# Two-layer modulated transformer encoder with attention, gated and plain MLPs

A Trainium2 kernel in Tile, and a series of changes to it. Each change is traced through the code, then its result is given.

The kernel computes a two-layer encoder: rotary attention and an MLP in layer 0, a spatially gated MLP and an MLP in layer 1, each with shift, scale and gate columns kept in the constant tile `mod`. Products with the weights split operands into `F32R` high and low parts and accumulate three products in PSUM. The columns of `mod` come from two sources among others: `Slabs`, stepped in the attention loop on the Pool and tensor engines, and `mods`, which pops `pending` and forms dot products on the vector engine with `cond[0]`. SBUF tiles share tagged slots ("t" 58, "x" 16, "w" 4, "s" 5, and a "c" tag in a pool that `cut` reopens). Data dependencies, slot releases and the `pin` calls order the engines.

## The inputs

The reference program's inputs, by name, type and shape:

~~~text
x: float32 [1, 1024, 1024]
c: float32 [1, 1024]
ada_w: float32 [2, 1024, 6144]
ada_b: float32 [2, 6144]
norm1_g: float32 [2, 1024]
norm2_g: float32 [2, 1024]
attn_w_qkv: float32 [1, 1024, 1536]
attn_q_norm_g: float32 [1, 64]
attn_k_norm_g: float32 [1, 64]
attn_w_o: float32 [1, 1024, 1024]
gmlp_w_in: float32 [1, 1024, 6144]
gmlp_b_in: float32 [1, 6144]
gmlp_ln_g: float32 [1, 3072]
gmlp_ln_b: float32 [1, 3072]
gmlp_w_s: float32 [1, 16, 128, 128]
gmlp_b_s: float32 [1, 16, 128]
gmlp_w_out: float32 [1, 3072, 1024]
mlp_w_in: float32 [2, 1024, 4096]
mlp_w_out: float32 [2, 4096, 1024]
~~~

## The kernel

This version passes the check below. Parts that the changes do not touch are left out, as marked.

~~~python
import math
from contextlib import ExitStack
import numpy as np
import concourse.bass as bass
import concourse.tile as tile
from concourse import mybir
from concourse._compat import with_exitstack
from concourse.masks import make_identity
F32 = mybir.dt.float32
F32R = mybir.dt.float32r
AF = mybir.ActivationFunctionType
ALU = mybir.AluOpType
AX = mybir.AxisListType
PSUM = bass.MemoryType.PSUM
P = 128
D = 1024
KT = 8
SEQ = 1024
HALF = 512
NH = 16
NKV = 4
HD = 64
EPS = 1e-6
CB = 512
INS = (
    "xT", "cond", "condc", "ada", "adan", "ada_b", "ng", "wqkv", "qkg", "wo", "wu", "wv", "bu", "bv",
    "lng", "lnb", "ws", "bs", "wgo", "wi", "wm", "rope", "sel",
)
@with_exitstack
def encoder_kernel(ctx: ExitStack, tc: tile.TileContext, t: dict, out: bass.AP):
    nc = tc.nc
    V, S, G, T = nc.vector, nc.scalar, nc.gpsimd, nc.tensor
    const = ctx.enter_context(tc.tile_pool(name="const", bufs=1))
    small = ctx.enter_context(tc.tile_pool(name="small", bufs=3))
    mem = ctx.enter_context(tc.tile_pool(name="mem", bufs=1))
    uid = [0]
    def nm(s):
        uid[0] += 1
        return f"{s}_{uid[0]}"
    def pin(ins):
        tc.keep_in_program_order(ins)
    def slot(dt=F32, shape=(P, 512)):
        return mem.tile(list(shape), dt, tag="t", name=nm("t"), bufs=SLOTS["t"])
    def xslot(dt=F32):
        return mem.tile([P, 512], dt, tag="x", name=nm("x"), bufs=SLOTS["x"])
    part = {}
    def cut(n):
        if part:
            part["es"].close()
        es = ExitStack()
        part.update(es=es, n=n, pool=es.enter_context(tc.tile_pool(name=nm("part"), bufs=1)))
    def cwide(dt=F32, shape=(1024,)):
        return part["pool"].tile([P] + list(shape), dt, tag="c", name=nm("c"), bufs=4)
    def cslot(dt=F32):
        return part["pool"].tile([P, 512], dt, tag="c", name=nm("c"), bufs=8)
    def wide(tag, dt=F32, shape=(1024,)):
        if tag == "c":
            return cwide(dt, shape)
        return mem.tile([P] + list(shape), dt, tag=tag, name=nm(tag), bufs=SLOTS[tag])
    def f32(ap):
        return ap.bitcast(F32)
    ident = const.tile([P, P], F32, name="ident")
    make_identity(nc, ident)
    identr = const.tile([P, P], F32R, name="identr")
    V.tensor_copy(identr, ident)
    ones = const.tile([P, P], F32, name="ones")
    V.memset(ones, 1.0)
    epst = const.tile([P, 1], F32, name="epst")
    V.memset(epst, EPS)
    kw = (KT, P)
    plan = [(("wo", m), kw) for m in (*range(KT), *range(WA))]
    issued = []
    def issue_w():
        key, shape = plan[len(issued)]
        raw = wide("w", F32, shape)
        src = t[key[0]]
        for i in key[1:]:
            src = src[i]
        nc.sync.dma_start(raw, src)
        hi = wide("s", F32R, shape)
        lo = wide("s", F32R, shape)
        S.copy(hi, raw)
        G.tensor_tensor(lo, raw, f32(hi), ALU.subtract)
        issued.append((key, hi, lo))
    used = [0]
    def load_w(*key):
        i = used[0]
        used[0] += 1
        while len(issued) < min(i + 1 + AHEAD, len(plan)):
            issue_w()
        k, hi, lo = issued[i]
        issued[i] = None
        assert k == key, (k, key)
        return hi, lo
    mod = const.tile([P, 2, 6, KT], F32, name="mod")
    adab = const.tile([P, 2, 6, KT], F32, name="adab")
    condc = const.tile([P, KT], F32, name="condc")
    ng = const.tile([P, 2, 2, KT], F32, name="ng")
    amod = const.tile([P, 2, 2, KT], F32, name="amod")
    cond = []
    def mod_load(layer, j, k, tag="w", late=True):
        raw = wide(tag)
        ld = nc.sync.dma_start(raw, t["ada"][layer, j * KT + k])
        if tag == "w" and late:
            pin(ld)
        acc = mod[:, layer, j, k : k + 1]
        ins = V.scalar_tensor_tensor(raw, raw, 1.0, cond[0], ALU.mult, ALU.mult, accum_out=acc)
        if late:
            pin(ins)
        V.tensor_tensor(acc, acc, adab[:, layer, j, k : k + 1], ALU.add)
    def mod_scale(layer, which, k):
        V.scalar_tensor_tensor(amod[:, layer, which, k : k + 1], mod[:, layer, 3 * which + 1, k : k + 1],
                               1.0, ng[:, layer, which, k : k + 1], ALU.add, ALU.mult)
    pending = [(1, j, k) for j in (3, 5) for k in range(KT)]
    class Slabs:
        def __init__(self, groups):
            self.load = [(g, dt) for g in groups for dt in range(KT)]
            self.work = list(self.load)
            self.raw, self.acc, self.ends, self.n = {}, {}, [], 0
        def ahead(self, n):
            while self.load and len(self.raw) < n:
                g, dt = self.load.pop(0)
                self.raw[(g, dt)] = wide("w")
                nc.sync.dma_start(self.raw[(g, dt)], t["adan"][g[0], g[1], dt])
        def step(self, bank):
            self.n += 1
            if self.ends and self.n >= self.ends[0][0]:
                self.end(self.ends.pop(0)[1], bank)
            if not self.work:
                return
            self.ahead(3)
            g, dt = self.work.pop(0)
            raw = self.raw.pop((g, dt))
            if dt == 0:
                self.acc[g] = wide("s")
                pin(G.tensor_scalar(self.acc[g], raw, condc[:, 0:1], None, ALU.mult))
            else:
                pin(G.tensor_scalar(raw, raw, condc[:, dt : dt + 1], None, ALU.mult))
                pin(G.tensor_tensor(self.acc[g], self.acc[g], raw, ALU.add))
            if dt == KT - 1:
                self.ends.append((self.n + 2, g))
        def end(self, g, bank):
            layer, j = g
            acc = self.acc.pop(g)
            ps = bank("am")[:, :KT]
            for k in range(KT):
                pin(T.matmul(ps[:, k : k + 1], acc[:, k * P : (k + 1) * P], ones[:, 0:1], start=True, stop=True))
            V.tensor_tensor(mod[:, layer, j], ps, adab[:, layer, j], ALU.add)
            if j in (1, 4):
                which = j // 3
                V.scalar_tensor_tensor(amod[:, layer, which], mod[:, layer, j], 1.0, ng[:, layer, which],
                                       ALU.add, ALU.mult)
    slabs = Slabs([(0, 2), (0, 4), (0, 3), (0, 5), (1, 1), (1, 0), (1, 2), (1, 4)])
    def mods(n, tag="w"):
        for _ in range(min(n, len(pending))):
            layer, j, k = pending.pop(0)
            mod_load(layer, j, k, tag)
            if j in (1, 4):
                mod_scale(layer, j // 3, k)
    def rsqrt_small(ms, n):
        sd = small.tile([P, n], F32, tag="sd", name=nm("sd"))
        S.activation(sd, ms, AF.Sqrt)
        y = small.tile([P, n], F32, tag="y", name=nm("y"))
        V.reciprocal(y, sd)
        e = small.tile([P, n], F32, tag="e", name=nm("e"))
        V.tensor_tensor(e, y, y, ALU.mult)
        V.tensor_tensor(e, e, ms, ALU.mult)
        V.tensor_scalar(e, e, -0.5, 1.5, ALU.mult, ALU.add)
        r = small.tile([P, n], F32, tag="r", name=nm("r"))
        V.tensor_tensor(r, y, e, ALU.mult)
        return r
    class SquareSum:
        def __init__(self):
            self.acc = None
        def add(self, xk, eng=V):
            sq = slot()
            S.activation(sq, xk, AF.Square)
            if self.acc is None:
                self.acc = sq
            else:
                eng.tensor_tensor(self.acc, self.acc, sq, ALU.add)
    def norm_rstd(sqs, bank):
        return norm_rb(norm_ss(sqs, bank), bank)
    def norm_ss(sqs, bank):
# ... lines 185 to 188 left out
        ms = small.tile([P, 4], F32, tag="ms", name=nm("ms"))
# ... lines 190 to 194 left out
        return dg
    def norm_rb(dg, bank):
        ps = bank("rb")
        T.matmul(ps, ones, dg, start=True, stop=True)
        rb = slot()
        S.copy(rb, ps)
        return rb
    def norm_u(xk, layer, which, k, rb):
        u = slot()
        V.scalar_tensor_tensor(u, xk, amod[:, layer, which, k : k + 1], rb, ALU.mult, ALU.mult)
        return u
    def norm_hl(u, layer, which, k):
        sh = mod[:, layer, 3 * which, k : k + 1]
        hi = slot(F32R)
# ... lines 209 to 211 left out
        return hi, lo
    def norm_apply(xt, layer, which, rb):
        us, hs = [], []
        for k in range(KT + 1):
# ... lines 216 to 219 left out
        return hs
    def split(src, eng=None):
        hi, lo = slot(F32R), slot(F32R)
        S.copy(hi, src)
        (eng or V).tensor_tensor(lo, src, f32(hi), ALU.subtract)
        return hi, lo
    def norm_h(xk, layer, which, k, rb, eng):
        u = slot()
        eng.tensor_tensor(u, xk, rb, ALU.mult)
        S.activation(u, u, AF.Identity, scale=amod[:, layer, which, k : k + 1],
                     bias=mod[:, layer, 3 * which, k : k + 1])
        return u
    def forms_a(xt, layer, which, rb):
        f = {"raw": {}}
        def step(k):
            if k < KT:
                f["raw"][k] = norm_h(xt[k], layer, which, k, rb, G if k in NA else V)
            if k:
                f[("1" if k < 5 else "2", (k - 1) % 4)] = split(f["raw"][k - 1])
        f["todo"] = [lambda k=k: step(k) for k in range(KT + 1)]
        return f
    def more(f, n=1, left=0):
        while f["todo"] and (n > 0 or (left is not None and len(f["todo"]) > left)):
            f["todo"].pop(0)()
            n -= 1
    def forms_b(f, xt, layer, which, rb, order):
        raw = f.pop("raw")
        src = {q: [None] * 4 for q in "345678"}
# ... lines 248 to 268 left out
        return [lambda kt=kt: forms(kt) for kt in range(4)] + [lambda q=q: later(q) for q in order]
    def winograd(wsrc, npair, f, sink, first=0, hook=None):
        kept = min(first, 2)
        loads = [2 * p for p in range(kept)] + [2 * p + 1 for p in range(kept)]
        loads += list(range(2 * kept, 2 * npair))
        raws = {}
        passing = {}
        def load():
            if loads:
                m = loads.pop(0)
# ... lines 279 to 321 left out
        def run(q, p):
            hi, lo = sf.pop((q, p))
            ps = (bank_y if q in "257" else bank_x)("w" + q)
            for kt in range(4):
                th, tl = f[(q, kt)]
                a = slice(kt * P, (kt + 1) * P)
                T.matmul(ps, hi[:, a], th, start=kt == 0, stop=False)
                T.matmul(ps, hi[:, a], tl, start=False, stop=False)
                T.matmul(ps, lo[:, a], th, start=False, stop=kt == 3)
            if q == "1":
                c1[p] = cslot()
                S.copy(c1[p], ps)
            elif q == "2":
                c = cslot()
                V.tensor_tensor(c, ps, c1[p], ALU.add)
                sink(c, 2 * p, 0)
            elif q == "6":
                V.tensor_tensor(c1[p], ps, c1[p], ALU.add)
            elif q == "5":
                c3[p] = cslot()
                V.tensor_tensor(c3[p], ps, c1[p], ALU.add)
            elif q == "4":
                V.tensor_tensor(c1[p], ps, c1[p], ALU.add)
            elif q == "7":
                c = c1.pop(p)
                V.tensor_tensor(c, ps, c, ALU.add)
                sink(c, 2 * p + 1, 0)
                c = cslot()
                V.tensor_tensor(c, ps, c3[p], ALU.add)
                sink(c, 2 * p + 1, 1)
            elif q == "3":
                c = c3.pop(p)
                V.tensor_tensor(c, ps, c, ALU.add)
                sink(c, 2 * p, 1)
# ... lines 356 to 370 left out
    def load_x(hf, k):
        x_ = xslot()
        nc.sync.dma_start(x_, t["xT"][k * P : (k + 1) * P, hf * HALF : (hf + 1) * HALF])
        return x_
    p_x = ctx.enter_context(tc.tile_pool(name="p_x", bufs=4, space=PSUM))
    def bank_x(s, shape=(P, 512), dt=F32):
        return p_x.tile(list(shape), dt, tag="mm", name=nm(s))
    def bank_y(s, shape=(P, 512), dt=F32):
        return p_y.tile(list(shape), dt, tag="mm", name=nm(s))
    rowsum = const.tile([P, 8, NH], F32, name="rowsum")
    es_a = ctx.enter_context(ExitStack())
    ps_s = es_a.enter_context(tc.tile_pool(name="ps_s", bufs=2, space=PSUM))
    def bank_s(s, shape=(P, 512), dt=F32):
        return ps_s.tile([P, SEQ], dt, tag="s", name=nm(s))[: shape[0], : shape[1]]
# ... lines 385 to 388 left out
    if True:
        wq = {}
        def qkv_w(cb, kp, eng, keep=False):
            raw = wide("c", F32, (2, CB))
            nc.sync.dma_start(raw, t["wqkv"][cb, kp])
            for i in range(2):
                if not keep:
                    hi, lo = slot(F32R), slot(F32R)
                else:
                    hl = wide("s" if kp < 2 else "w", F32R)
                    hi, lo = hl[:, :CB], hl[:, CB:]
                S.copy(hi, raw[:, i])
                eng.tensor_tensor(lo, raw[:, i], f32(hi), ALU.subtract)
                wq[(cb, 2 * kp + i)] = (hi, lo)
        def qkv_mm(cb, kp, ps, hp):
            for i in range(2):
                k = 2 * kp + i
                wh, wl = wq[(cb, k)]
                for j in range(4):
                    hh = hp[k][0][:, j * P : (j + 1) * P]
                    hl = hp[k][1][:, j * P : (j + 1) * P]
                    T.matmul(ps[j], hh, wh, start=k == 0, stop=False)
                    T.matmul(ps[j], hh, wl, start=False, stop=False)
                    T.matmul(ps[j], hl, wh, start=False, stop=k == KT - 1)
        def banks(y):
            if not y:
                return [bank_x("qkv") for _ in range(4)]
            r = []
            for _ in range(2):
                b = ps_s.tile([P, SEQ], F32, tag="s", name=nm("qkv"))
                r += [b[:, :512], b[:, 512:]]
            return r
        def k_copies(ps):
            raws = []
            for jj in range(2):
                raw = slot()
                for i in range(2):
                    S.copy(raw[:, i * 256 : (i + 1) * 256], ps[2 * jj + i][:, :256])
                raws.append(raw)
            return raws
        def q_copies(ps):
            raws = []
            for j in range(4):
                raw = slot()
                S.copy(raw, ps[j])
                raws.append(raw)
            return raws
        def values(hf, ps):
            for j in range(4):
                v_ = slot(F32R)
                vv = v_.rearrange("p (g s d) -> p g s d", g=NKV, s=2)
                pv = ps[j][:, 256:].rearrange("p (g d) -> p g d", g=NKV)
                S.copy(vv[:, :, 0], pv)
                pin(V.tensor_tensor(vv[:, :, 1], pv, f32(vv[:, :, 0]), ALU.subtract))
                vt[hf * 4 + j] = v_
        def heads(ap, nt=1):
            return ap.rearrange("p (t h d) -> p t h d", t=nt, d=HD)
        def qk_sums(src):
            ss = small.tile([P, len(src), 8], F32, tag="qss", name=nm("qss"))
# ... lines 448 to 467 left out
        def q_sums(src):
            return qk_rstd(qk_sums(src))
# ... lines 470 to 472 left out
        def q_rope(hf, cb, src, r, js):
            for j in js:
                d = qk_rope(src[j], 0, hf * 4 + j)
                qk_scale(d, r, j)
                qn[(hf * 4 + j, cb - 1)] = d
        def k_rows(hf, src):
            kd = [qk_rope(src[j], 1, hf * 4 + 2 * j, 2) for j in range(2)]
            r = qk_rstd(qk_sums(src))
            for j in range(2):
                qk_scale(kd[j], r, j)
            return kd
        def k_split(kd):
            kk = []
            for j in range(4):
                kh, kl = slot(F32R), slot(F32R)
                src = heads(kd[j // 2], 2)[:, j % 2].unsqueeze(2).broadcast_to([P, NKV, 2, HD])
                hv = kh.rearrange("p (g s d) -> p g s d", g=NKV, s=2)
                S.copy(hv, src)
                V.tensor_tensor(kl.rearrange("p (g s d) -> p g s d", g=NKV, s=2), src, f32(hv), ALU.subtract)
                kk.append((kh, kl))
            return kk
        def kstacks(hf, kk, bank):
            for g in range(NKV):
                for s in range(2):
                    pt = bank("kt", dt=F32R)
                    for j in range(4):
                        T.transpose(pt[:, j * P : (j + 1) * P], kk[j][s][:, g * P : (g + 1) * P], identr)
                    d_ = xslot(F32R)
                    S.copy(d_, f32(pt))
                    kst[(g, hf, s)] = d_
        row = wide("c")
        nc.sync.dma_start(row[0:1, :], t["cond"])
        S.activation(row[0:1, :], row[0:1, :], AF.Silu)
        nc.sync.dma_start(condc, t["condc"])
        S.activation(condc, condc, AF.Silu)
        xs = [load_x(0, k) for k in range(KT)]
        cond[:] = [wide("s")]
        for i in range(2):
            ps = bank_x("cb")
            T.matmul(ps, ones[0:1, :], row[0:1, i * 512 : (i + 1) * 512], start=True, stop=True)
            S.copy(cond[0][:, i * 512 : (i + 1) * 512], ps)
        sq0, sq1 = SquareSum(), SquareSum()
        for k in range(KT):
            sq0.add(xs[k])
        for l in range(2):
            nc.sync.dma_start(adab[:, l], t["ada_b"][l])
            nc.sync.dma_start(ng[:, l], t["ng"][l])
        rb = norm_rstd(sq0, bank_x)
        hs = []
        def first_h(kp):
            us = []
# ... lines 524 to 528 left out
            for k in (2 * kp, 2 * kp + 1):
                us.append(norm_u(xs[k], 0, 0, k, rb))
            for i in range(2):
                hs.append(norm_hl(us[i], 0, 0, 2 * kp + i))
        rt = []
        def tables():
            cs = [slot(), slot()]
            nc.sync.dma_start(cs[0], t["rope"][0])
            nc.sync.dma_start(cs[1], t["rope"][1])
            gb = wide("c")
            for i in range(2):
                for s in range(2):
                    nc.sync.dma_start(gb[:, (2 * i + s) * HD : (2 * i + s + 1) * HD],
                                      t["qkg"][i, s : s + 1].broadcast_to([P, HD]))
            for i in range(2):
                row = []
                for s in range(2):
                    r_ = slot()
                    g_ = gb[:, (2 * i + s) * HD : (2 * i + s + 1) * HD]
                    V.scalar_tensor_tensor(
                        r_.rearrange("p (a d) -> p a d", d=HD),
                        cs[s].rearrange("p (a d) -> p a d", d=HD),
                        0.125 if i == 0 else 1.0,
                        g_.unsqueeze(1).broadcast_to([P, 8, HD]), ALU.mult, ALU.mult)
                    row.append(r_)
                rt.append(row)
        pk, pq = banks(True), banks(False)
        for cb, kp in ((0, 0), (0, 1), (1, 0), (0, 2), (1, 1), (0, 3), (1, 2), (1, 3)):
            if cb == 0:
                first_h(kp)
            qkv_w(cb, kp, V if cb else G, cb == 0)
            if (cb, kp) == (1, 2):
                rk = k_copies(pk)
                values(0, pk)
                tables()
                qkv_w(2, 0, G)
            if (cb, kp) == (1, 3):
                kd = k_rows(0, rk)
            qkv_mm(cb, kp, pq if cb else pk, hs)
        xs1 = [load_x(1, k) for k in range(KT)]
        ps = banks(True)
        kk = k_split(kd)
        qkv_w(2, 1, G)
        qkv_mm(2, 0, ps, hs)
        r1 = q_copies(pq)
        rr = q_sums(r1)
        qkv_w(2, 2, G)
        qkv_mm(2, 1, ps, hs)
        q_rope(0, 1, r1, rr, (0, 1))
        for k in range(KT):
            sq1.add(xs1[k])
        qkv_w(2, 3, G)
        qkv_mm(2, 2, ps, hs)
        rb1 = norm_rstd(sq1, bank_x)
        q_rope(0, 1, r1, rr, (2, 3))
        kstacks(0, kk, bank_x)
        hs1 = norm_apply(xs1, 0, 0, rb1)
        qkv_mm(2, 3, ps, hs)
        pk = banks(False)
        qkv_mm(0, 0, pk, hs1)
        qkv_mm(0, 1, pk, hs1)
        rr = q_sums(ps)
        qkv_mm(0, 2, pk, hs1)
        q_rope(0, 2, ps, rr, (0, 1, 2, 3))
        qkv_mm(0, 3, pk, hs1)
        rk = k_copies(pk)
        values(1, pk)
        pq = banks(True)
        qkv_w(2, 0, V, True)
        qkv_mm(1, 0, pq, hs1)
        kd = k_rows(1, rk)
        qkv_w(2, 1, V, True)
        qkv_mm(1, 1, pq, hs1)
        kk = k_split(kd)
        qkv_mm(1, 2, pq, hs1)
        qkv_w(2, 2, V, True)
        kstacks(1, kk, bank_x)
        qkv_mm(1, 3, pq, hs1)
        qkv_w(2, 3, V, True)
        r1 = q_copies(pq)
        ps = banks(False)
        qkv_mm(2, 0, ps, hs1)
        rr = q_sums(r1)
        qkv_mm(2, 1, ps, hs1)
        q_rope(1, 1, r1, rr, (0, 1))
    x = [[None] * KT, [None] * KT]
    on = {}
    sel = []
    ot = {}
    rT = {}
    def load_sel():
        for i in range(2):
            raw, s_ = slot(F32, (32, 512)), slot(F32R, (32, 512))
            nc.sync.dma_start(raw, t["sel"][:, i * 512 : (i + 1) * 512])
            V.tensor_copy(s_, raw)
            sel.append(s_)
    def wo_sums(hf):
        ri = small.tile([P, 4, NH], F32, tag="ri", name=nm("ri"), bufs=1)
        V.reciprocal(ri, rowsum[:, 4 * hf : 4 * hf + 4])
        rs = small.tile([P, 4, 2, NH], F32R, tag="rs", name=nm("rs"), bufs=1)
        V.tensor_copy(rs[:, :, 0], ri)
        V.tensor_tensor(rs[:, :, 1], ri, f32(rs[:, :, 0]), ALU.subtract)
        pt = bank_x("rt", (32, 512), F32R)
        for j in range(4):
            T.transpose(pt[:, j * P : (j + 1) * P], rs[:, j].rearrange("p s h -> p (s h)"), identr)
        rT[hf] = slot(F32R, (32, 512))
        S.copy(rT[hf], f32(pt))
    def wo_prep(hf, dt):
        pb = bank_x("bc")
        T.matmul(pb, sel[dt // 4][:, (dt % 4) * P : (dt % 4 + 1) * P], rT[hf], start=True, stop=True)
        o_ = ot.pop((dt, hf))
        V.tensor_tensor(o_, o_, pb, ALU.mult)
        hi, lo = slot(F32R), slot(F32R)
        S.copy(hi, o_)
        (G, V)[hf].tensor_tensor(lo, o_, f32(hi), ALU.subtract)
        on[(dt, hf)] = (hi, lo)
    def wo_mm(m, halves, bank):
        wh, wl = load_w("wo", m)
        ps = {hf: bank("wo") for hf in halves}
# ... lines 648 to 657 left out
    with ExitStack() as es:
        def q_stage(qq, g):
            qh = []
            for j in range(2):
                q_ = qn[(2 * qq + j, g // 2)]
                src = q_[:, (g % 2) * 256 : (g % 2) * 256 + 256].rearrange("p (h d) -> p h d", h=4)
                d_ = slot(F32R)
                dv = d_.rearrange("p (h s d) -> p h s d", h=4, s=2)
                G.tensor_copy(dv[:, :, 0], src)
                G.tensor_tensor(dv[:, :, 1], src, f32(dv[:, :, 0]), ALU.subtract)
                qh.append(d_)
            return qh
        def q_trans(qh, hp, qst, bank=bank_x):
            pt = bank("qt", dt=F32R)
            for h in range(2):
                for j in range(2):
                    pin(T.transpose(pt[:, (2 * h + j) * P : (2 * h + j + 1) * P],
                                    qh[j][:, (2 * hp + h) * P : (2 * hp + h + 1) * P], identr))
            d_ = slot(F32R)
            pin(S.copy(d_, f32(pt)))
            qst.append(d_)
        class Unit:
            pass
        def s_stage(u, j):
            ps = ps_s.tile([P, SEQ], F32, tag="s", name=nm("s"))
            lhs = u.qst[u.h4 // 2][:, ((u.h4 % 2) * 2 + j) * P : ((u.h4 % 2) * 2 + j + 1) * P]
            for sh in range(2):
                for s in range(2):
                    pin(T.matmul(ps[:, sh * 512 : (sh + 1) * 512], lhs, kst[(u.g, sh, s)],
                                 start=s == 0, stop=s == 1))
            mx = small.tile([P, 1], F32, tag="mx", name=nm("mx"))
            pin(V.tensor_reduce(mx, ps, AX.X, ALU.max, negate=True))
            u.s.append((ps, mx))
        def e_stage(u, j):
            ps, mx = u.s[j]
            p_ = wide("c")
            pin(S.activation(p_, ps, AF.Exp, bias=mx,
                             accum_out=rowsum[:, 2 * u.qq + j, u.head : u.head + 1]))
            u.p.append(p_)
# ... lines 697 to 710 left out
        def v_stage(u, sp):
# ... lines 712 to 714 left out
            for s in range(2):
                st = 2 * sp + s
                for part, src in ((0, hi), (1, lo)):
                    pin(T.matmul(u.po, vt[st][:, u.g * P : (u.g + 1) * P], src[:, s * 256 : (s + 1) * 256],
                                 start=st == 0 and part == 0, stop=st == 7 and part == 1))
            if sp < 3:
                return
            dt, hf = u.head // 2, u.qq // 2
            if (dt, hf) not in ot:
                ot[(dt, hf)] = slot()
            a = (u.head % 2) * 64
            b = 64 - a
            dst = ot[(dt, hf)][a : a + 64, (u.qq % 2) * 256 : (u.qq % 2) * 256 + 256]
            pin(S.copy(dst, u.po[b : b + 64]))
            src = slot()[a : a + 64, :256]
            pin(S.copy(src, u.po[a : a + 64]))
            u.fin = (dst, src)
        def f_stage(u, _):
            dst, src = u.fin
            pin(G.tensor_tensor(dst, src, dst, ALU.add))
        stages = dict(s=s_stage, e=e_stage, t=t_stage, h=h_stage, v=v_stage, f=f_stage)
        units = []
        for qq in range(4):
            for g in range(NKV):
                for h4 in range(4):
                    u = Unit()
                    u.qq, u.g, u.h4, u.head = qq, g, h4, 4 * g + h4
                    u.s, u.p, u.t, u.pt = [], [], [], []
                    units.append(u)
        nu = len(units)
        qh = q_stage(0, 0)
        nxt = []
        qkv_mm(2, 2, ps, hs1)
        q_trans(qh, 0, nxt, bank_s)
        q_trans(qh, 1, nxt, bank_s)
        q_rope(1, 1, r1, rr, (2, 3))
        units[0].qst = nxt
        s_stage(units[0], 0)
        e_stage(units[0], 0)
        qkv_mm(2, 3, ps, hs1)
        s_stage(units[0], 1)
        e_stage(units[0], 1)
        r2 = q_copies(ps)
        rr2 = []
        deferred.append(lambda: rr2.append(q_sums(r2)))
        for j in range(4):
            deferred.append(lambda j=j: q_rope(1, 2, r2, rr2[0], (j,)))
        del hs, hs1, xs, xs1, rb, rb1, ps, pk, pq, rk, kk, kd, sq0, sq1, wq, r1
        for i in range(nu + 2):
            u0 = units[i] if i < nu else None
            u1 = units[i - 1] if 0 < i <= nu else None
            u2 = units[i - 2] if i > 1 else None
            if u0:
                if i % 4 == 0:
                    qst, nxt = nxt, []
                u0.qst = qst
            for op in ORDER.split():
                f, w, j = op[0], int(op[1]), int(op[2])
                if f == "m":
                    if deferred:
                        deferred.pop(0)()
                    elif WO_AT <= i < WO_AT + 10:
                        if i == WO_AT:
                            load_sel()
                        elif i == WO_AT + 1:
                            wo_sums(0)
                        else:
                            wo_prep(0, i - WO_AT - 2)
                    elif i >= nu:
                        mods(1)
                    slabs.step(bank_x)
                elif f == "q":
                    if i % 4 == 1 and w == 0 and i + 3 < nu:
                        qh = q_stage(units[i + 3].qq, units[i + 3].g)
                    if i % 4 > 1 and w == 1 and i + 2 < nu:
                        q_trans(qh, i % 4 - 2, nxt)
                else:
                    u = (u0, u1, u2)[w]
                    if u and (i or f not in "se"):
                        stages[f](u, j)
            if i == nu - 1:
                x[0] = [load_x(0, k) for k in range(KT)]
            if i == nu:
                wo_mm(0, (0,), bank_x)
        del qn, kst, vt
    es_a.close()
    p_y = ctx.enter_context(tc.tile_pool(name="p_y", bufs=4, space=PSUM))
    class Out:
        def __init__(self, wsrc, forms, nblk, gate):
            self.wsrc, self.forms, self.nblk, self.gate = wsrc, forms, nblk, gate
            self.n = 28 * nblk
            self.w, self.raw, self.f, self.sf, self.acc = {}, {}, {}, {}, {}
            self.last2 = last2 = (nblk - 2, nblk - 1)
            self.units = [(b, q, p) for b in range(nblk - 2) for q in "1264753" for p in range(4)]
            self.units += [(b, q, p) for b in last2 for q in "12647" for p in range(4)]
            self.units += [(b, q, p) for q in "53" for p in range(4) for b in last2]
            todo = []
            def at(i, fn, *args):
                todo.append((max(i, -OUT_PRE), len(todo), fn, args))
            for i, (b, q, p) in enumerate(self.units):
                if q == "1":
                    at(i - LO - LW, self.load_w, b, "11", p)
                elif q == "2":
                    at(i - LO - (LW if b else LW2), self.load_w, b, "22", p)
                    if p % 2 == 0:
                        at(i - LO - LW, self.load_w2, b, "12", p // 2)
                        at(i - LO - (LW if b else LW2), self.load_w2, b, "21", p // 2)
            tiles = []
            for i in range(0, self.n - 16, 4):
                tiles += [(i + kt, self.units[i][:2] + (kt,)) for kt in range(4)]
            for i in (self.n - 16, self.n - 8):
                tiles += [(i + 4 * j + kt - FM, (b, self.units[i][1], kt)) for j, b in enumerate(last2) for kt in range(4)]
            for i, k in tiles:
                at(i - FS - FA, self.load_f, k)
            for i, k in tiles:
                at(i - FS, self.split_f, k)
            for i in range(self.n):
                at(i - LO, self.prep, i)
            self.todo = sorted(todo, key=lambda e: e[:2])
        def ahead(self, i):
            while self.todo and self.todo[0][0] <= i:
                _, _, fn, args = self.todo.pop(0)
                fn(*args)
# ... lines 838 to 850 left out
        def split_f(self, k):
            self.f[k] = split(self.raw.pop(k))
        def prep(self, i):
# ... lines 854 to 867 left out
            V.tensor_tensor(lo, src, f32(hi), ALU.subtract)
        def run(self, hook=None, done=None):
            for i in range(self.n):
                self.ahead(i)
                b, q, p = self.units[i]
                hi, lo = self.sf.pop(i)
                two = q in "53" and b in self.last2
                begin, end = not two or b == self.last2[0], not two or b == self.last2[1]
                if begin:
                    ps = (bank_x, bank_y)[(i // 2 if two else i) % 2]("out")
                for kt in range(4):
                    th, tl = self.f[(b, q, kt)]
                    a = slice(kt * P, (kt + 1) * P)
                    T.matmul(ps, hi[:, a], th, start=begin and kt == 0, stop=False)
                    T.matmul(ps, hi[:, a], tl, start=False, stop=False)
                    T.matmul(ps, lo[:, a], th, start=False, stop=end and kt == 3)
                j = i - self.n + 16
                if 0 <= j < 8:
                    self.add(1, j % 2, j // 2, self.acc[("67"[j % 2], j // 2)])
                if end:
                    self.take(i, b, q, p, ps, done)
                if hook:
                    hook(i)
        def add(self, hf, j, p, v):
            m = 2 * p + j
            V.scalar_tensor_tensor(x[hf][m], v, self.gate[:, m : m + 1], x[hf][m], ALU.mult, ALU.add)
        def take(self, i, b, q, p, ps, done):
            acc = self.acc
            def add(hf, j, v):
                self.add(hf, j, p, v)
# ... lines 898 to 931 left out
    OUT_FORMS = "1234567"
    dram = ctx.enter_context(tc.tile_pool(name="dram", bufs=1, space=bass.MemoryType.DRAM))
# ... lines 934 to 942 left out
    def early(q):
        return {(0, 0): "1", (1, 0): "2", (1, 1): "3"}.get(q)
    def forms_dram(n):
        return [{q: dram.tile([P, 512], F32, name=nm("hf")) for q in OUT_FORMS} for _ in range(n)]
    def mlp(layer, f, sqB, done, hook):
# ... lines 948 to 952 left out
        def sink(c, m, hf):
# ... lines 954 to 958 left out
            if q:
                nc.scalar.dma_start(hidden[p][q], c)
                if q == "1" and p < FIRST:
                    del quad[(m, hf)]
                elif q == "2" and p < FIRST:
                    quad[(m - 1, 0)] = slot()
                    nc.sync.dma_start(quad[(m - 1, 0)], hidden[p]["1"])
# ... lines 966 to 970 left out
        def at(i):
            more(f, RW, None)
            if i == HB:
                rest.append(norm_ss(sqB, bank_y))
            elif i == HB + 1:
                rest[:] = forms_b(f, x[1], layer, 1, norm_rb(rest[0], bank_y), "5473")
            elif i > HB and rest:
                rest.pop(0)()
            if stores and i % 7 > 0 and i % 7 != 6:
                stores.pop(0)()
            out_.ahead(i - n)
        winograd(lambda m: t["wi"][layer, m], 16, f, sink, FIRST, at)
        while stores:
            stores.pop(0)()
        def at_out(i):
            if i == CUT:
                cut(4)
            if hook and i >= out_.n - 16:
                hook(i - out_.n + 16)
        out_.run(at_out, done)
    wo_sums(1)
    for m in range(1, WA):
        if m == 1:
            x[1] = [load_x(1, k) for k in range(KT)]
        for dt in PREP[m - 1] if m < 4 else ():
            wo_prep(1, dt)
        wo_mm(m, (0,), bank_y)
        mods(WOM[m])
    for m in range(WA, KT):
        wo_mm(m, (0, 1), bank_y)
        mods(WOM[m])
    for m in range(WA):
        wo_mm(m, (1,), bank_y)
        if m == 0:
            fA = norm_ss(sqA, bank_x)
        elif m == 1:
            fA = forms_a(x[0], 0, 1, norm_rb(fA, bank_x))
        if m:
            more(fA, RQ, None)
    cond.clear()
    bu = const.tile([P, 24], F32, name="bu")
    lng = const.tile([P, 24], F32, name="lng")
    lnb = const.tile([P, 24], F32, name="lnb")
    nc.sync.dma_start(bu, t["bu"])
    nc.sync.dma_start(lng, t["lng"])
    nc.sync.dma_start(lnb, t["lnb"])
    sq = {0: SquareSum(), 1: SquareSum()}
    fg = []
    def add_sq(hf, m):
        sq[hf].add(x[hf][m], V if hf else G)
    def norm_hook(layer, which, bank):
        dg = []
        def hook(m):
            if m == HK:
                dg.append(norm_ss(sq[0], bank))
                sq[0] = SquareSum()
            elif m == HK + 2:
                fg.append(forms_a(x[0], layer, which, norm_rb(dg[0], bank)))
                more(fg[-1], 1, None)
            elif m > HK + 2:
                more(fg[-1], (m % 2) if m < 12 else RO, None)
# ... lines 1032 to 1042 left out
    xd = [[dram.tile([P, 512], F32, name=nm("xd")) for _ in range(KT)] for _ in range(2)]
    vd = [[dram.tile([2, P, 2, 256], F32, name=nm("vd")) for _ in range(4)] for _ in range(6)]
    st = small.tile([P, 8, 6, 6], F32, tag="st", name="st", bufs=1)
# ... lines 1046 to 1048 left out
    def wino_v(f, hook):
        raws = {}
        def load(p, i, half):
            odd = p % 2
            for kp in (2 * half, 2 * half + 1):
# ... lines 1054 to 1164 left out
    def gmlp(f, sqB, done, hook):
# ... lines 1166 to 1180 left out
        mv = small.tile([P, 8, 2], F32, tag="mv", name=nm("mv"), bufs=1)
        for j in range(8):
            V.bn_aggr(mv[:, j], st[:, j].rearrange("p a b -> p (a b)"))
        ms = small.tile([P, 8], F32, tag="ms", name=nm("ms"))
        V.tensor_scalar(ms, mv[:, :, 1], EPS, None, ALU.add)
        r = rsqrt_small(ms, 8)
        nmr = small.tile([P, 8], F32, tag="nmr", name=nm("nmr"))
# ... lines 1188 to 1229 left out
        def at(i, fn, *args):
            steps.append((i, len(steps), fn, args))
# ... lines 1232 to 1244 left out
        def upto(i):
            while steps and steps[0][0] <= i:
                _, _, fn, args = steps.pop(0)
                fn(*args)
        n = 12 * 7
        def at_u(i):
            upto(i)
            if stores:
                stores.pop(0)()
            out_.ahead(i - n)
        upto(-1)
        winograd(lambda m: t["wu"][m], 12, f, sink, 0, at_u)
        upto(n + 9)
        while stores:
            stores.pop(0)()
        def load_xs(hf, odd):
            for k in range(odd, KT, 2):
                x[hf][k] = xslot()
                nc.sync.dma_start(x[hf][k], xd[hf][k])
        load_xs(0, 0)
        XL = {2: (0, 1), 6: (1, 0), 10: (1, 1)}
        def at_out(i):
            if i == CUT:
                cut(4)
            if i in XL:
                load_xs(*XL[i])
            if i >= out_.n - 16:
                hook(i - out_.n + 16)
        out_.run(at_out, done)
    sqB = sq[1]
    sq[1] = SquareSum()
    gmlp(fg[0], sqB, add_sq, norm_hook(1, 1, bank_y))
    def store(hf, m):
        nc.sync.dma_start(out[m * P : (m + 1) * P, hf * HALF : (hf + 1) * HALF], x[hf][m])
    mlp(1, fg[1], sq[1], store, None)
    part["es"].close()
SLOTS = {"t": 58, "x": 16, "w": 4, "s": 5}
AHEAD = 1
LA = 3
LAV = 3
SD = 9
TA = 3
FIRST = 6
OUT_PRE = 6
FS = 5
FA = 3
LO = 3
FM = 4
TG = ((0, 0), (1, 0), (1, 1), (0, 1))
CUT = 8
LW = 5
IG = 30
SW = 3
WA = 6
LW2 = 2
HK = 1
HB = 2
HBV = 2
WO_AT = 53
RO = 1
RQ = 3
RW = 2
NA = (7,)
NB = ((3, 7), (3, 7))
WOM = (0, 2, 2, 2, 2, 2, 2, 2)
PREP = ((0, 1, 2), (3, 4, 5), (6, 7))
ORDER = "s00 v20 t10 q10 h10 t11 e00 s01 h11 t12 h12 v21 t13 e01 h13 v22 v23 q00 f20 m00"
def _pack(inp):
    a = {k: np.ascontiguousarray(v) for k, v in inp.items()}
    t = {}
    t["xT"] = a["x"][0].T
    t["cond"] = a["c"]
    t["condc"] = a["c"][0].reshape(KT, P).T
    t["ada"] = a["ada_w"].transpose(0, 2, 1).reshape(2, 48, P, D)
    t["adan"] = a["ada_w"].reshape(2, KT, P, 6, D).transpose(0, 3, 1, 2, 4)
    t["ada_b"] = a["ada_b"].reshape(2, 6, KT, P).transpose(0, 3, 1, 2)
    t["ng"] = np.stack([a["norm1_g"], a["norm2_g"]], 1).reshape(2, 2, KT, P).transpose(0, 3, 1, 2)
    perm = np.concatenate([np.arange(0, HD, 2), np.arange(1, HD, 2)])
    hp = (np.arange(20)[:, None] * HD + perm[None]).reshape(-1)
    w = a["attn_w_qkv"][0]
    wq, wk, wv = w[:, hp[:1024]], w[:, hp[1024:1280]], w[:, 1280:]
    w = np.concatenate([wk, wv, wq], 1)
    t["wqkv"] = w.reshape(4, 2, P, 3, CB).transpose(3, 0, 2, 1, 4)
    sw = np.concatenate([perm[32:], perm[:32]])
    gq, gk = a["attn_q_norm_g"][0], a["attn_k_norm_g"][0]
    t["qkg"] = np.stack([np.stack([gq[perm], gq[sw]]), np.stack([gk[perm], gk[sw]])])
    t["wo"] = a["attn_w_o"][0].reshape(KT, P, KT, P).transpose(2, 1, 0, 3)
    gw = a["gmlp_w_in"][0]
    t["wu"] = gw[:, :3072].reshape(KT, P, 24, P).transpose(2, 1, 0, 3)
    t["wv"] = gw[:, 3072:].reshape(4, 2, P, 6, CB).transpose(3, 0, 2, 1, 4)
    t["bu"] = a["gmlp_b_in"][0, :3072].reshape(24, P).T
    t["bv"] = a["gmlp_b_in"][:, 3072:]
    t["lng"] = a["gmlp_ln_g"][0].reshape(24, P).T
    t["lnb"] = a["gmlp_ln_b"][0].reshape(24, P).T
    t["ws"] = a["gmlp_w_s"][0].transpose(2, 0, 1).reshape(P, 2048)
    t["bs"] = a["gmlp_b_s"].reshape(1, 2048)
    t["wgo"] = a["gmlp_w_out"][0].reshape(3, 4, 2, P, 2, 2, 2, P).transpose(0, 6, 2, 4, 3, 5, 1, 7).reshape(
        3, 2, 2, 2, P, 2, CB)
    t["wi"] = a["mlp_w_in"].reshape(2, KT, P, 32, P).transpose(0, 3, 2, 1, 4)
    t["wm"] = a["mlp_w_out"].reshape(2, 4, 4, 2, P, 2, 2, 2, P).transpose(0, 1, 7, 3, 5, 4, 6, 2, 8).reshape(
        2, 4, 2, 2, 2, P, 2, CB)
    pos = np.arange(SEQ)
# ... lines 1347 to 1360 left out
def kernel(**inputs):
# ... lines 1362 to 1366 left out
    for k, v in t.items():
        arrays[f"in_{k}_dram"] = v
        aps[k] = nc.dram_tensor(f"in_{k}_dram", v.shape, mybir.dt.from_np(v.dtype), kind="ExternalInput").ap()
    out = nc.dram_tensor("out_0_dram", (D, SEQ), F32, kind="ExternalOutput").ap()
# ... lines 1371 to 1376 left out
~~~

## The check

Each version is built for the chip and then run in the instruction-level simulator with its race detector on. The run must end, and the outputs must be finite and agree with the reference within bounds. A version can fail by a data race (a PSUM bank conflict among them), a semaphore race, a deadlock, NaN or inf, wrong values, a read of memory that it has not written, or a refusal by the build. The simulator fills memory that was never written with NaN and refuses most reads of bytes that still belong to an earlier tile. Tile gives a tile its slot at its first write; tiles of one tag take their slots in the order in which the code first writes them, while other ready work may be reordered; a deadlock over slots is found when the kernel is built.

## Change 1, to the kernel above

~~~diff
--- before.py
+++ after.py
@@ -98,6 +98,11 @@
     ng = const.tile([P, 2, 2, KT], F32, name="ng")
     amod = const.tile([P, 2, 2, KT], F32, name="amod")
     cond = []
+    def load_cond(tile_):
+        cond[:] = [tile_]
+        nc.sync.dma_start(tile_, t["cond"].broadcast_to([P, D]))
+    def silu_cond():
+        pin(S.activation(cond[0], cond[0], AF.Silu))
     def mod_load(layer, j, k, tag="w", late=True):
         raw = wide(tag)
         ld = nc.sync.dma_start(raw, t["ada"][layer, j * KT + k])
@@ -111,7 +116,8 @@
     def mod_scale(layer, which, k):
         V.scalar_tensor_tensor(amod[:, layer, which, k : k + 1], mod[:, layer, 3 * which + 1, k : k + 1],
                                1.0, ng[:, layer, which, k : k + 1], ALU.add, ALU.mult)
-    pending = [(1, j, k) for j in (3, 5) for k in range(KT)]
+    pending = [(0, j, k) for j in (2, 4, 3, 5) for k in range(KT)]
+    pending += [(1, j, k) for j in (3, 5) for k in range(KT)]
     class Slabs:
         def __init__(self, groups):
             self.load = [(g, dt) for g in groups for dt in range(KT)]
~~~

This change defines two unused helpers, `load_cond` and `silu_cond`, and puts 32 layer-0 entries ahead of the 16 layer-1 entries in `pending`, with every `mods` call left as it was. Two things are to be checked: whether `mod[:, 1, 3]` and `mod[:, 1, 5]` are written before they are read, and whether the `mod` columns that both `mod_load` and `Slabs.end` write hold the right values for their readers.

`mods(1)` is reached at `i` 64 and 65, since `nu` is 64, and `WOM[m]` is 2 for each `m` from 1 to 7. That is 2 + 14 = 16 pops from a list of 48 entries, and they take `(0, 2, k)` and `(0, 4, k)`. Both layer-1 groups stay at the tail. `cond.clear()` then empties the list that `mod_load` indexes as `cond[0]`, and `slabs` lists neither `(1, 3)` nor `(1, 5)`. Later `norm_hook(1, 1, bank_y)` builds `forms_a`, whose `norm_h` passes `bias=mod[:, layer, 3 * which, k : k + 1]`. With layer 1 and `which` 1 this is `mod[:, 1, 3, k]`, a column that was left unwritten.

`Slabs.end` fills group `(0, 2)` at step 10 and `(0, 4)` at step 18, both before `i` 64. `mod_load` afterwards writes the same dot product through `accum_out` and adds `adab` within one call, so a reader finds a finished sum from either writer. The shared columns hold; the read of `mod` in layer 1 does not.

Verdict: it reads memory that it has not written, or goes out of bounds.

Result: the version read memory that it had not written, or went out of bounds.

~~~text
RuntimeError: Attempt to read data for sbuf tensor mod_75 (id: 10) accessed memory that's uninitialized
~~~

## Change 2, to the kernel above

~~~diff
--- before.py
+++ after.py
@@ -1306,8 +1306,9 @@
 RW = 2
 NA = (7,)
 NB = ((3, 7), (3, 7))
-WOM = (0, 2, 2, 2, 2, 2, 2, 2)
+WOM = (0, 2, 1, 1, 2, 3, 4, 1)
 PREP = ((0, 1, 2), (3, 4, 5), (6, 7))
+QM = (1, 0, 0, 1, 0, 1, 3, 2, 4, 3, 0, 1)
 ORDER = "s00 v20 t10 q10 h10 t11 e00 s01 h11 t12 h12 v21 t13 e01 h13 v22 v23 q00 f20 m00"
 def _pack(inp):
     a = {k: np.ascontiguousarray(v) for k, v in inp.items()}
@@ -1315,8 +1316,8 @@
     t["xT"] = a["x"][0].T
     t["cond"] = a["c"]
     t["condc"] = a["c"][0].reshape(KT, P).T
+    t["adan"] = a["ada_w"].reshape(2, KT, P, 6, D).transpose(0, 3, 1, 2, 4)
     t["ada"] = a["ada_w"].transpose(0, 2, 1).reshape(2, 48, P, D)
-    t["adan"] = a["ada_w"].reshape(2, KT, P, 6, D).transpose(0, 3, 1, 2, 4)
     t["ada_b"] = a["ada_b"].reshape(2, 6, KT, P).transpose(0, 3, 1, 2)
     t["ng"] = np.stack([a["norm1_g"], a["norm2_g"]], 1).reshape(2, 2, KT, P).transpose(0, 3, 1, 2)
     perm = np.concatenate([np.arange(0, HD, 2), np.arange(1, HD, 2)])
~~~

This change redistributes the counts in `WOM`, adds a tuple `QM` that nothing reads, and moves the `adan` entry ahead of `ada` in `_pack`. Two things are to be checked: whether the `mods` calls still empty `pending` before `cond.clear()`, and whether the pinned `mod_load` transfers and the `load_w` tiles can share the four "w" slots in the new order without a cycle of waits.

`pending` holds 16 entries, eight each for `(1, 3)` and `(1, 5)`. The loop calls `mods(1)` at `i` 64 and 65. `range(1, WA)` with `WA` 6 adds 2 + 1 + 1 + 2 + 3 = 9, and `range(WA, KT)` adds 4 + 1 = 5. The sum is 16, so the last entry is popped at `m` 7, ahead of the third `wo_mm` loop and of `cond.clear()`. `adan` is looked up by its key, so its place in `_pack` carries no meaning.

`WOM[1]` keeps its value, so the order first differs after `wo_mm` at `m` 2, when all slab steps are over. From there a "w" tile of `mod_load` has its last access in the pinned `V.scalar_tensor_tensor` of the same call, and one of `issue_w` in the `G.tensor_tensor` of the same call. In code order one of four slots is open at a time. The "s" tag needs `cond[0]` plus two weight pairs under `AHEAD` 1, which is five of five, and the slots of a new pair wait only for matmuls of an earlier `wo_mm`. Each of these waits points backwards, so no cycle forms.

Verdict: it passes the check.

Result: the version passed the check.

## Change 3, on top of change 2

This one passes the check and is taken as given; a later change starts from it.

~~~diff
--- before.py
+++ after.py
@@ -98,6 +98,11 @@
     ng = const.tile([P, 2, 2, KT], F32, name="ng")
     amod = const.tile([P, 2, 2, KT], F32, name="amod")
     cond = []
+    def load_cond(tile_):
+        cond[:] = [tile_]
+        nc.sync.dma_start(tile_, t["cond"].broadcast_to([P, D]))
+    def silu_cond():
+        pin(S.activation(cond[0], cond[0], AF.Silu))
     def mod_load(layer, j, k, tag="w", late=True):
         raw = wide(tag)
         ld = nc.sync.dma_start(raw, t["ada"][layer, j * KT + k])
@@ -111,7 +116,8 @@
     def mod_scale(layer, which, k):
         V.scalar_tensor_tensor(amod[:, layer, which, k : k + 1], mod[:, layer, 3 * which + 1, k : k + 1],
                                1.0, ng[:, layer, which, k : k + 1], ALU.add, ALU.mult)
-    pending = [(1, j, k) for j in (3, 5) for k in range(KT)]
+    pending = [(0, j, k) for j in (2, 4, 3, 5) for k in range(KT)]
+    pending += [(1, j, k) for j in (3, 5) for k in range(KT)]
     class Slabs:
         def __init__(self, groups):
             self.load = [(g, dt) for g in groups for dt in range(KT)]
@@ -150,7 +156,7 @@
                 which = j // 3
                 V.scalar_tensor_tensor(amod[:, layer, which], mod[:, layer, j], 1.0, ng[:, layer, which],
                                        ALU.add, ALU.mult)
-    slabs = Slabs([(0, 2), (0, 4), (0, 3), (0, 5), (1, 1), (1, 0), (1, 2), (1, 4)])
+    slabs = Slabs([(1, 1), (1, 0), (1, 2), (1, 4)])
     def mods(n, tag="w"):
         for _ in range(min(n, len(pending))):
             layer, j, k = pending.pop(0)
@@ -503,14 +509,14 @@
         row = wide("c")
         nc.sync.dma_start(row[0:1, :], t["cond"])
         S.activation(row[0:1, :], row[0:1, :], AF.Silu)
-        nc.sync.dma_start(condc, t["condc"])
-        S.activation(condc, condc, AF.Silu)
         xs = [load_x(0, k) for k in range(KT)]
         cond[:] = [wide("s")]
         for i in range(2):
             ps = bank_x("cb")
             T.matmul(ps, ones[0:1, :], row[0:1, i * 512 : (i + 1) * 512], start=True, stop=True)
             S.copy(cond[0][:, i * 512 : (i + 1) * 512], ps)
+        nc.sync.dma_start(condc, t["condc"])
+        S.activation(condc, condc, AF.Silu)
         sq0, sq1 = SquareSum(), SquareSum()
         for k in range(KT):
             sq0.add(xs[k])
@@ -586,30 +592,40 @@
         qkv_mm(2, 3, ps, hs)
         pk = banks(False)
         qkv_mm(0, 0, pk, hs1)
+        mods(QM[0], "c")
         qkv_mm(0, 1, pk, hs1)
+        mods(QM[1], "c")
         rr = q_sums(ps)
         qkv_mm(0, 2, pk, hs1)
+        mods(QM[2], "c")
         q_rope(0, 2, ps, rr, (0, 1, 2, 3))
         qkv_mm(0, 3, pk, hs1)
+        mods(QM[3], "c")
         rk = k_copies(pk)
         values(1, pk)
         pq = banks(True)
         qkv_w(2, 0, V, True)
         qkv_mm(1, 0, pq, hs1)
+        mods(QM[4], "c")
         kd = k_rows(1, rk)
         qkv_w(2, 1, V, True)
         qkv_mm(1, 1, pq, hs1)
+        mods(QM[5], "c")
         kk = k_split(kd)
         qkv_mm(1, 2, pq, hs1)
+        mods(QM[6], "c")
         qkv_w(2, 2, V, True)
         kstacks(1, kk, bank_x)
         qkv_mm(1, 3, pq, hs1)
+        mods(QM[7], "c")
         qkv_w(2, 3, V, True)
         r1 = q_copies(pq)
         ps = banks(False)
         qkv_mm(2, 0, ps, hs1)
+        mods(QM[8], "c")
         rr = q_sums(r1)
         qkv_mm(2, 1, ps, hs1)
+        mods(QM[9], "c")
         q_rope(1, 1, r1, rr, (0, 1))
     x = [[None] * KT, [None] * KT]
     on = {}
@@ -745,6 +761,7 @@
         qh = q_stage(0, 0)
         nxt = []
         qkv_mm(2, 2, ps, hs1)
+        mods(QM[10], "c")
         q_trans(qh, 0, nxt, bank_s)
         q_trans(qh, 1, nxt, bank_s)
         q_rope(1, 1, r1, rr, (2, 3))
@@ -752,6 +769,7 @@
         s_stage(units[0], 0)
         e_stage(units[0], 0)
         qkv_mm(2, 3, ps, hs1)
+        mods(QM[11], "c")
         s_stage(units[0], 1)
         e_stage(units[0], 1)
         r2 = q_copies(ps)
@@ -782,7 +800,8 @@
                             wo_prep(0, i - WO_AT - 2)
                     elif i >= nu:
                         mods(1)
-                    slabs.step(bank_x)
+                    if i % 2 or i >= nu:
+                        slabs.step(bank_x)
                 elif f == "q":
                     if i % 4 == 1 and w == 0 and i + 3 < nu:
                         qh = q_stage(units[i + 3].qq, units[i + 3].g)
@@ -983,8 +1002,14 @@
         while stores:
             stores.pop(0)()
         def at_out(i):
-            if i == CUT:
+            if i == MO[0] - 6:
                 cut(4)
+                if pending:
+                    load_cond(cwide())
+            elif pending and i == MO[0] - 2:
+                silu_cond()
+            if pending and i >= MO[0] and (i - MO[0]) % MO[1] < MO[2]:
+                mods(1, "c")
             if hook and i >= out_.n - 16:
                 hook(i - out_.n + 16)
         out_.run(at_out, done)
@@ -1291,6 +1316,7 @@
 LO = 3
 FM = 4
 TG = ((0, 0), (1, 0), (1, 1), (0, 1))
+MO = (14, 3, 1)
 CUT = 8
 LW = 5
 IG = 30
@@ -1301,6 +1327,7 @@
 HB = 2
 HBV = 2
 WO_AT = 53
+MODS = 32
 RO = 1
 RQ = 3
 RW = 2
~~~

## Change 4, to the kernel above

~~~diff
--- before.py
+++ after.py
@@ -150,7 +150,7 @@
                 which = j // 3
                 V.scalar_tensor_tensor(amod[:, layer, which], mod[:, layer, j], 1.0, ng[:, layer, which],
                                        ALU.add, ALU.mult)
-    slabs = Slabs([(0, 2), (0, 4), (0, 3), (0, 5), (1, 1), (1, 0), (1, 2), (1, 4)])
+    slabs = Slabs([(1, 1), (1, 0), (1, 2), (1, 4)])
     def mods(n, tag="w"):
         for _ in range(min(n, len(pending))):
             layer, j, k = pending.pop(0)
@@ -503,14 +503,14 @@
         row = wide("c")
         nc.sync.dma_start(row[0:1, :], t["cond"])
         S.activation(row[0:1, :], row[0:1, :], AF.Silu)
-        nc.sync.dma_start(condc, t["condc"])
-        S.activation(condc, condc, AF.Silu)
         xs = [load_x(0, k) for k in range(KT)]
         cond[:] = [wide("s")]
         for i in range(2):
             ps = bank_x("cb")
             T.matmul(ps, ones[0:1, :], row[0:1, i * 512 : (i + 1) * 512], start=True, stop=True)
             S.copy(cond[0][:, i * 512 : (i + 1) * 512], ps)
+        nc.sync.dma_start(condc, t["condc"])
+        S.activation(condc, condc, AF.Silu)
         sq0, sq1 = SquareSum(), SquareSum()
         for k in range(KT):
             sq0.add(xs[k])
@@ -568,16 +568,20 @@
         xs1 = [load_x(1, k) for k in range(KT)]
         ps = banks(True)
         kk = k_split(kd)
-        qkv_w(2, 1, G)
+        qkv_w(2, 1, V)
         qkv_mm(2, 0, ps, hs)
         r1 = q_copies(pq)
+        for k in range(3):
+            sq1.add(xs1[k])
         rr = q_sums(r1)
-        qkv_w(2, 2, G)
+        qkv_w(2, 2, V)
         qkv_mm(2, 1, ps, hs)
+        for k in range(3, 6):
+            sq1.add(xs1[k])
         q_rope(0, 1, r1, rr, (0, 1))
-        for k in range(KT):
+        qkv_w(2, 3, V)
+        for k in range(6, KT):
             sq1.add(xs1[k])
-        qkv_w(2, 3, G)
         qkv_mm(2, 2, ps, hs)
         rb1 = norm_rstd(sq1, bank_x)
         q_rope(0, 1, r1, rr, (2, 3))
~~~

This change cuts `slabs` to its four layer-1 groups, moves the `condc` load, gives three `qkv_w` subtractions to `V`, and spreads the `sq1.add` calls over the QKV steps. Two things are to be checked: whether the reordered "t" tiles of `sq1` and `qkv_w` get slots without a cycle of waits, and whether `mod[:, 0, 2]` to `mod[:, 0, 5]` are written before they are read.

Each `qkv_w` without `keep` opens four "t" tiles, a high and a low part for two rows, and `qkv_mm` reads them later. When `qkv_w(2, 2, V)` runs, the printed tiles in use are 12 in `hs`, 16 weight tiles of `cb` 1 that the second half reads again, 4 in `vt`, 4 in `rt`, 8 in `kk`, 4 in `r1`, 8 for two weight steps, and 1 for the accumulator of `sq1`. That is 57 of 58 slots. Starting `sq1` earlier lengthens the life of its one accumulator, and its adds wait on nothing later in the code, so this place adds no cycle.

The new `slabs` list is `(1, 1)`, `(1, 0)`, `(1, 2)`, `(1, 4)`, while `pending` holds `(1, 3)` and `(1, 5)`. The diff thus takes `(0, 2)` to `(0, 5)` out of the list that `Slabs.end` fills and gives them to no other. `forms_a(x[0], 0, 1, ...)` still leads to `norm_h`, whose `bias=mod[:, layer, 3 * which, k : k + 1]` is `mod[:, 0, 3, k]`; its `scale` comes from group `(0, 4)`, removed as well. The kernel reads columns of `mod` that were left unwritten.

Verdict: it reads memory that it has not written, or goes out of bounds.

Result: the version read memory that it had not written, or went out of bounds.

~~~text
RuntimeError: Attempt to read data for sbuf tensor mod_75 (id: 10) accessed memory that's uninitialized
~~~

## Change 5, on top of change 3

~~~diff
--- before.py
+++ after.py
@@ -798,7 +798,7 @@
                             wo_sums(0)
                         else:
                             wo_prep(0, i - WO_AT - 2)
-                    elif i >= nu:
+                    elif i % MODS == 1 or i >= nu:
                         mods(1)
                     if i % 2 or i >= nu:
                         slabs.step(bank_x)
~~~

This change adds a `mods(1)` call in the attention loop at each `i` with `i % MODS == 1`, when neither `deferred` nor the `WO_AT` window takes the branch. Two things are to be checked: whether `mod_load` and `Slabs.ahead` can share the four "w" slots without a cycle through pinned instructions, and whether the columns taken early have `cond[0]` and `adab` ready while the rest of `pending` is still completed.

`MODS` is 32, so `i % MODS == 1` matches 1, 33 and 65. Five closures were appended to `deferred` and one is popped per `i`, so `i` 1 takes the first branch, and 65 already satisfied `i >= nu`. One call is added, at `i` 33. `ahead(3)` holds at most three slab tiles before a pop, so two are open when `mod_load` opens its "w" tile: three of four slots. Its pinned `V.scalar_tensor_tensor` is the tile's last access and stands before the `slabs.step` of that `i`. Any slot it waits for is released by a slab's Pool operations traced earlier, which need `condc`, their own transfers and an "s" slot for `acc`, all supplied earlier in the code. No wait points forward.

`cond[0]` and `adab` are filled in the QKV phase, and `cond.clear()` comes only after the output projection. The pops before it are 16 from `QM`, 1, 2 and 14 from `WOM`: 33 of 48. The 15 left are taken in `mlp` at `i` 14 to 56 in steps of 3, where the version it starts from needed 16 up to 59. The reloaded `cond` is released sooner and one "c" tile fewer is opened, and with the last pop at `i` 56 of layer 0's `mlp` the columns are complete before layer 1 reads them.

Verdict: it passes the check.

Result: the version passed the check.
